# A change to a kernel

A Trainium2 kernel in Tile. Each change is traced through the code before it is run; then its result is given, and at the end why.

## The inputs

From the reference program:

~~~python
D_MODEL = 1024
BATCH = 1
SEQ = 2048
DEPTH = 1
GRID_W = 64
CTX_LEN = 256
HG_DIM = 128
HG_WIDTH = D_MODEL // 2
HG_HEADS = HG_WIDTH // HG_DIM
MLP_WIDTH = D_MODEL - HG_WIDTH
MLP_HEADS = 4
MLP_DIM = MLP_WIDTH // MLP_HEADS
MLP_CHUNK = 128
SCAN_CHUNK = 32
MIX_WIDTH = HG_WIDTH + MLP_WIDTH
PROJ_WIDTH = 5 * HG_WIDTH + 2 * MLP_WIDTH
D_FF = 2816
CONV_W = 3
EPS = 1e-6
kernel_name = "hybrid_hgrn2_gmlp_dit_prefix"
_drawn_inputs = setup_inputs
def setup_inputs(seed: int = 0) -> dict:
    key = jax.random.key(seed)
    ks = jax.random.split(key, 22)
    nrm = jax.random.normal
    L, D, F = DEPTH, D_MODEL, D_FF
    return {
        "x": nrm(ks[0], (BATCH, SEQ, D), jnp.float32),
        "c": nrm(ks[1], (BATCH, D), jnp.float32),
        "ctx": nrm(ks[2], (BATCH, CTX_LEN, D), jnp.float32),
        "c_ctx": nrm(ks[3], (D,), jnp.float32),
        "w_ada": nrm(ks[4], (L, D, 6 * D), jnp.float32) * (0.5 * D ** -0.5),
        "b_ada": nrm(ks[5], (L, 6 * D), jnp.float32) * 0.02,
        "norm_mix": 1.0 + 0.1 * nrm(ks[6], (L, D), jnp.float32),
        "norm_ffn": 1.0 + 0.1 * nrm(ks[7], (L, D), jnp.float32),
        "w_in": nrm(ks[8], (L, D, PROJ_WIDTH), jnp.float32) * D ** -0.5,
        "lb_logits_fwd": nrm(ks[9], (L, HG_WIDTH), jnp.float32),
        "lb_logits_bwd": nrm(ks[10], (L, HG_WIDTH), jnp.float32),
        "hg_norm": 1.0 + 0.1 * nrm(ks[11], (L, HG_WIDTH), jnp.float32),
        "sgu_norm_g": 1.0 + 0.1 * nrm(ks[12], (L, MLP_WIDTH), jnp.float32),
        "sgu_norm_b": 0.02 * nrm(ks[13], (L, MLP_WIDTH), jnp.float32),
        "w_spatial": nrm(ks[14], (L, MLP_HEADS, MLP_CHUNK, MLP_CHUNK), jnp.float32) * MLP_CHUNK ** -0.5,
        "b_spatial": 1.0 + 0.1 * nrm(ks[15], (L, MLP_HEADS, MLP_CHUNK), jnp.float32),
        "w_out": nrm(ks[16], (L, MIX_WIDTH, D), jnp.float32) * MIX_WIDTH ** -0.5,
        "w_up": nrm(ks[17], (L, D, 2 * F), jnp.float32) * D ** -0.5,
        "conv_w": nrm(ks[18], (L, CONV_W, CONV_W, F), jnp.float32) / CONV_W,
        "conv_b": 0.02 * nrm(ks[19], (L, F), jnp.float32),
        "w_down": nrm(ks[20], (L, F, D), jnp.float32) * F ** -0.5,
        "norm_final": 1.0 + 0.1 * nrm(ks[21], (D,), jnp.float32),
    }
def setup_inputs(seed=0):
    import zlib
    import numpy as np
    out = dict(_drawn_inputs(seed))
    spreads = {}
    factors = {'ctx': 200.0,
     'c_ctx': 123.725,
     'hg_norm': 3.737,
     'sgu_norm_g': 3.804,
     'sgu_norm_b': 25.181,
     'b_spatial': 3.641,
     'conv_b': 8.0}
    for name, (base, spread) in spreads.items():
        noise = np.random.default_rng([zlib.crc32(name.encode()), seed]).standard_normal(out[name].shape)
        drawn = base * np.exp(spread * noise) if base else spread * noise
        out[name] = __import__('jax').numpy.asarray(drawn.astype(out[name].dtype))
    for name, factor in factors.items():
        out[name] = (out[name] * factor).astype(out[name].dtype)
    return out
~~~

## The kernel

This version passes the check below. Parts that the changes do not touch are left out, as marked.

~~~python
from contextlib import ExitStack
import numpy as np
import concourse.bass as bass
from concourse import mybir
from concourse.masks import make_identity
from concourse._compat import with_exitstack
F32 = mybir.dt.float32
F32R = mybir.dt.float32r
BF16 = mybir.dt.bfloat16
U8 = mybir.dt.uint8
AF = mybir.ActivationFunctionType
ALU = mybir.AluOpType
PSUM = bass.MemoryType.PSUM
DRAM = bass.MemoryType.DRAM
P = 128
D = 1024
NK = D // P
SEQ = 2048
TH = SEQ // 2
NCH = TH // P
CTX = 256
HW = 512
NH = 4
# ... lines 24 to 29 left out
SB = 32
NB_ = LV.index(SB)
AL = 512
# ... lines 33 to 36 left out
        same = (i[:, None] // (2 * b)) == (i[None, :] // (2 * b))
        opp = (i[:, None] // b) != (i[None, :] // b)
        m.append(same & opp)
    m.append(np.eye(P, dtype=bool))
    return np.ascontiguousarray(np.stack(m, 1).reshape(P, 8 * P).astype(np.float32))
def view(t, off, dims):
    return bass.AP(t.tensor, t.offset + off, [list(t.ap[0])] + [list(d) for d in dims])
# ... lines 44 to 59 left out
def tile_trunk(ctx, tc, x, c, cx, c_ctx, w_ada, b_ada, norm_mix, norm_ffn, w_in, hg_norm, sgu_g, sgu_b,
# ... lines 61 to 63 left out
    ld = nc.sync.dma_start
    st = nc.sync.dma_start
    pin = tc.keep_in_program_order
    x = x[0]
    w_ada, w_in, w_out, w_up, w_down = w_ada[0], w_in[0], w_out[0], w_up[0], w_down[0]
    cst = ctx.enter_context(tc.tile_pool(name="cst", bufs=1))
    dr = ctx.enter_context(tc.tile_pool(name="dr", bufs=1, space=DRAM))
# ... lines 71 to 91 left out
    def rstd(pool, ss, n, scale, bias=EPS, keep=lambda i: i):
        r = pool.tile([P, 8], F32, tag="rs", name="rs", bufs=2)
        keep(G.tensor_scalar(out=r[:, :n], in0=ss, scalar1=scale, scalar2=bias, op0=ALU.mult, op1=ALU.add))
# ... lines 95 to 97 left out
    def split(hi, lo, raw, eng=None, keep=lambda i: i):
        keep(S.copy(hi, raw))
        (eng or G).tensor_sub(lo, raw, hi.bitcast(F32))
# ... lines 101 to 107 left out
        def add(self, g):
            self.tasks.append(g)
# ... lines 110 to 135 left out
    hg_q, df_q, bg_q = Pump(), Pump(), Pump()
    def slot():
        hg_q.slot()
        df_q.slot()
        bg_q.slot()
    es1, esh, esk, esw = ExitStack(), ExitStack(), ExitStack(), ExitStack()
    with es1:
        ps = es1.enter_context(tc.tile_pool(name="ps1", bufs=1, space=PSUM, reuse_waits="tile"))
        p1 = es1.enter_context(tc.tile_pool(name="p1", bufs=1, reuse_waits="tile"))
        pm = es1.enter_context(tc.tile_pool(name="pm", bufs=1, reuse_waits="tile"))
        pk = esk.enter_context(tc.tile_pool(name="pk", bufs=1, side="right", reuse_waits="tile"))
        ph = esh.enter_context(tc.tile_pool(name="ph", bufs=1, side="right", reuse_waits="tile"))
        wa = [p1.tile([P, NK, TH], F32, tag=t, name="wa", align_bytes=AL) for t in ("xl", "xh")]
        wsT = pm.tile([P, NH, P], F32, name="wsT")
        rh = pm.tile([P, NH, P], F32, name="rh")
        msk = pm.tile([P, NB_, SB], U8, name="msk")
        hf = [pm.tile([P, P], F32, name=f"hf{h}") for h in range(NH)]
        hb = [pm.tile([P, P], F32, name=f"hb{h}") for h in range(NH)]
        tb0 = [pm.tile([P, NCH], F32, name=f"tb0_{h}") for h in range(NH)]
        def bank(tag):
            return ps.tile([P, 512], F32, tag=tag, name=tag, bufs={"pj": 3, "sc": 2, "mi": 3}[tag])
        raws, turn = {"w": [0, 1, 2], "b": [1, 2]}, {"w": 0, "b": 0}
        def raw_tile(use="b"):
            turn[use] += 1
            return p1.tile([P, D], F32, tag=f"raw{raws[use][(turn[use] - 1) % len(raws[use])]}", name="raw")
        w_raw, w_free = {}, [0, 1]
        def load_raw(key):
            raw = raw_tile("w").rearrange("p (k c) -> p k c", c=P)
            ld(raw, w_in[:, key[0]:key[0] + P].rearrange("(k p) c -> p k c", p=P))
            w_raw[key] = raw
        w_late = []
        def split_w(key, late=False):
            if key not in w_raw:
                load_raw(key)
            raw, at = w_raw[key], w_free.pop(0)
            hi = p1.tile([P, NK, P], F32R, tag=f"whi{at}", name="whi", align_bytes=AL)
            lo = p1.tile([P, NK, P], F32R, tag=f"wlo{at}", name="wlo", align_bytes=AL)
            S.copy(hi, raw)
            def low():
                i = V.tensor_sub(lo, raw, hi.bitcast(F32))
                if late:
                    pin(i)
                del w_raw[key]
            w_late.append(low)
            if not late:
                split_low()
            return hi, lo, at
# ... lines 183 to 185 left out
        def put(dst, src, wait=2.5):
            hg_q.later(lambda: pin(st(dst, src)), wait)
        def x_sums():
            return pm.tile([P, 8], F32, tag="xss", name="xss", bufs=2)
        def x_square(xs, ss, i0=0, keep=pin):
            for i, xt in enumerate(xs):
                jk = pm.tile([P, D], BF16, tag="acc", name="xjk")
                keep(S.activation(jk, xt, AF.Square, accum_out=ss[:, i0 + i:i0 + i + 1]))
        def x_scale(xs, ss, keep=pin):
            r = rstd(pm, ss[:, :len(xs)], len(xs), 1.0 / D, keep=keep)
            for i, xt in enumerate(xs):
                keep(V.tensor_scalar(out=xt, in0=xt, scalar1=r[:, i:i + 1], scalar2=None, op0=ALU.mult))
# ... lines 198 to 203 left out
        def x_mod(pt, k, hi, lo, n, eng):
            fl = pm.tile([P, 512], F32, tag="sig", name="xfl", bufs=2)
            modulate(fl[:, :n], pt, 0, k, eng)
            split(hi, lo, fl[:, :n], V)
# ... lines 208 to 210 left out
        ld(cc[:, 0, :], c[0].rearrange("(p k) -> p k", k=8))
        ld(cc[:, 1, :], c_ctx.rearrange("(p k) -> p k", k=8))
        sg = pm.tile([P, 2, 8], F32, name="sg")
        wv = w_ada.rearrange("(p k) e -> p k e", k=8)
        wts, pa, nxt = {}, {}, {}
        pct = [bank("mi"), bank("mi"), bank("mi"), bank("sc")]
        xc = [raw_tile() for i in range(2)]
        acc = ph.tile([P, 2, 512], F32, tag="S", name="acc")
        cw = ph.tile([P, 8 * SB + 34], F32, tag="qs", name="cw")
# ... lines 220 to 222 left out
        def load_ada(g, qs=(0, 1)):
            for q in (qs,) if isinstance(qs, int) else qs:
                t = wa[g // 2][:, 4 * (g % 2) + 2 * q:4 * (g % 2) + 2 * q + 2, :]
                wts[g, q] = t.rearrange("p a (b e) -> p (a b) e", e=512)
                ld(wts[g, q], wv[:, 4 * q:4 * q + 4, g * 512:(g + 1) * 512])
# ... lines 228 to 236 left out
        def ada_columns(g):
# ... lines 238 to 241 left out
            cols = view(pv, 0, [[1, 2], [2, 4]])
            if g < 2:
                V.tensor_add(s1[:, :, sl], cols, view(bcol, 4 * g, [[0, 2], [1, 4]]))
            else:
                V.tensor_mul(a1[:, :, sl], cols, view(nmix, 4 * (g % 2), [[0, 2], [1, 4]]))
                V.tensor_add(a1[:, :, sl], a1[:, :, sl], view(nb, 4 * (g % 2), [[0, 2], [1, 4]]))
# ... lines 248 to 251 left out
        chl = pk.tile([P, NK, CTX], F32R, tag="F", name="ch", align_bytes=AL)
        cll = ph.tile([P, NK, CTX], F32R, tag="Q", name="cl", align_bytes=AL)
        def ctx_mods(k0):
            fls = [pm.tile([P, 512], F32, tag="sig", name="xfl", bufs=2) for i in range(2)]
            def part(i, n, eng):
                modulate(fls[i][:, n * CTX:(n + 1) * CTX], pct[k0 // 2 + i][:, n * CTX:(n + 1) * CTX], 1, k0 + 2 * i + n, eng)
            def hi(i):
                S.copy(chl[:, k0 + 2 * i:k0 + 2 * i + 2, :], fls[i].rearrange("p (k c) -> p k c", c=CTX))
            def lo(i):
                k = slice(k0 + 2 * i, k0 + 2 * i + 2)
                V.tensor_sub(cll[:, k, :], fls[i].rearrange("p (k c) -> p k c", c=CTX), chl[:, k, :].bitcast(F32))
# ... lines 263 to 270 left out
        def key_tile(tag, shape=(P, TH), dtype=F32, name="K"):
            return pk.tile(list(shape), dtype, tag=tag, name=name, bufs=3 if tag == "M" else 2, align_bytes=AL)
        xg = [ph.tile([P, D], F32, tag="vt", name="xg", bufs=2) for i in range(2)]
        xg += [ph.tile([P, D], F32, tag="sgt", name="xg"), key_tile("R", name="xg")]
        x_rows = [x[i * P:(i + 1) * P, :] for i in range(2 * NCH)]
        with tc.manual_schedule():
            load_ada(2)
            for i in range(2):
                ld(xc[i], cx[0][i * P:(i + 1) * P, :])
# ... lines 280 to 285 left out
            load_raw((0, CTX))
            load_ada(1)
            load_raw((HW, CTX))
# ... lines 289 to 302 left out
            ss = x_sums()
            x_square(xc, ss, keep=lambda i: i)
            x_scale(xc, ss, keep=lambda i: i)
            ada_products(0, 0)
            for k in range(NK):
                for i in range(2):
                    o = (k % 2) * 256 + i * P
                    T.transpose(pct[k // 2][:, o:o + P], xc[i][:, k * P:(k + 1) * P], ident)
            ada_products(0, 1)
            ada_copy(0)
            ada_columns(0)
            ada_products(3, 0)
            load_raw((2 * HW, CTX))
            for i in range(4):
                ld(xg[i], x_rows[i])
            ctx_mods(0)
            ada_products(3, 1)
            ada_copy(3)
            nxt[0, CTX] = split_w((0, CTX))
            ada_products(1, 0)
            ada_columns(3)
            opened[0, 0] = bank("pj")
            w_products(opened[0, 0][:, :CTX], nxt[0, CTX], chl, cll, slice(0, CTX), 0, 4)
            nxt[HW, CTX] = split_w((HW, CTX))
            ada_products(1, 1)
# ... lines 328 to 333 stand in the diff
            for k in range(NK):
                pt = bank("mi")
                for i in range(4):
                    pin(T.transpose(pt[:, i * P:(i + 1) * P], xs[i][:, k * P:(k + 1) * P], ident))
                sl = slice(g0 * P, g0 * P + 512)
                x_mod(pt, k, xh[:, k, sl], xl[:, k, sl], 512, S if k % 2 else V)
                if k % 2:
                    yield 1.6
# ... lines 342 to 355 stand in the diff
                if i == 3:
                    x_scale(xs, ss2)
                yield w
# ... lines 359 to 364 stand in the diff
            n = 0
            for g in range(0, NCH, 2):
                for i in range(2):
                    ld(xs[i], x_rows[NCH + g + i])
                yield 6.0
                ss = x_sums()
                x_square(xs, ss)
                x_scale(xs, ss)
                yield 6.0
                for k in range(0, NK, 2):
                    pt = bank("mi")
                    for kk in range(2):
                        for i in range(2):
                            o = kk * 256 + i * P
                            pin(T.transpose(pt[:, o:o + P], xs[i][:, (k + kk) * P:(k + kk + 1) * P], ident))
                    sp = sps[n % 2]
                    n += 1
                    for kk in range(2):
                        sl = slice(kk * 256, kk * 256 + 256)
                        x_mod(pt[:, sl], k + kk, sp[:, 0, sl], sp[:, 1, sl], 256, S)
                    for t, d in ((0, xh_d), (1, xl_d)):
                        st(d[:, k:k + 2, g * P:g * P + 256], sp[:, t, :].bitcast(F32).rearrange("p (k c) -> p k c", k=2))
                    yield 2.2
        def misc():
            mf = pm.tile([P, NB_, SB], F32, tag="gu", name="mf", bufs=2)
            for i in range(0, P, SB):
                ld(mf[i:i + SB], masks.rearrange("p (l j) -> p l j", j=P)[i:i + SB, :NB_, i:i + SB])
            V.tensor_copy(msk, mf)
            yield 1.0
            wsr = pm.tile([P, NH, P], F32, tag="nt", name="wsr", bufs=2)
            ld(wsr, w_sp[0].rearrange("h p q -> p h q"))
            bsb = pm.tile([P, NH, P], F32, tag="nt", name="bsb", bufs=2)
            ld(bsb, b_sp[0:1].broadcast_to([P, NH, P]))
            yield 5.0
            pv = bank("mi")
            for h in range(NH):
                T.transpose(pv[:, h * P:(h + 1) * P], wsr[:, h, :], ident)
            V.tensor_copy(wsT, pv.rearrange("p (h q) -> p h q", q=P))
            yield 2.5
            pv = bank("mi")
            for h in range(NH):
                T.matmul(pv[:, h * P:(h + 1) * P], ones, wsT[:, h, :], start=True, stop=True)
            for h in range(NH):
                V.scalar_tensor_tensor(out=rh[:, h, :], in0=pv[:, h * P:(h + 1) * P], scalar=sgb[:, h:h + 1],
                                       in1=bsb[:, h, :], op0=ALU.mult, op1=ALU.add)
            yield 0.0
        def conv_taps():
            cw = conv_w[0].rearrange("a b (f p) -> (a b f) p", p=P)
            for i in range(2):
                tr = raw_tile()[:99, :P]
                ld(tr, cw[i * 99:(i + 1) * 99, :])
# ... lines 416 to 419 left out
        def level_update(arr, W, B, tot, kk):
            n = W // (2 * B)
            nb = W // B
            o = view(arr, 0, [[2 * B, n], [W + B, 2], [1, B]])
            if kk:
                t = view(tot, nb + 1, [[2, n], [-(nb + 1), 2], [0, B]])
            else:
                t = view(tot, 1, [[2, n], [nb - 1, 2], [0, B]])
            V.tensor_mul(o, o, t)
        def next_tot(tot, W, B):
            nb = W // B
            od = B in (1, 4, 16, 64)
            t2 = ph.tile([P, 2 * (W // (2 if od else 4))], F32, tag=f"T{int(od)}", name="tot")
            t2 = t2[:, :nb].rearrange("p (d n) -> p d n", d=2)
            pin(V.tensor_mul(t2, tot[:, :, 0::2], tot[:, :, 1::2]))
            return t2
        def run_banks(banks, peek=None):
            keys = [(b[0], b[2]) for b in banks]
            tail = [(peek, 512)] if peek is not None else []
            for i, (col, n0, n, sink, pre) in enumerate(banks):
                if pre is not None:
                    pre()
                up = list(dict.fromkeys(keys[i:] + tail))
# ... lines 443 to 449 stand in the diff
                hiT, loT = (chl, cll) if n == CTX else (xh, xl)
                sl = slice(n0, n0 + n)
                k0 = 4 if (i, n0) in opened else 0
                pj = opened.pop((i, n0)) if k0 else bank("pj")
                for k in range(k0, NK):
                    if k and n == 512:
                        slot()
                        if k == 3:
                            split_low()
                        if k == 6 and len(up) > 2 and up[2] not in nxt and not w_raw:
                            load_raw(up[2])
                    w_products(pj[:, :n], (hi, lo), hiT, loT, sl, k, k + 1)
                sink()(n0, n, pj[:, :n])
                slot()
                if keys[i] not in keys[i + 1:]:
                    w_free.append(nxt.pop(keys[i])[2])
        def tile_banks(col, sink, W=TH, pre=None):
            return [(col, n0, min(512, W), sink, pre if n0 == 0 else None) for n0 in range(0, W, 512)]
        def sink_gate(F, K, d_t, d_k):
            def f(n0, n, pj):
                S.activation(F[:, d_t, n0:n0 + n], pj, AF.Sigmoid)
                S.activation(K[:, d_k, n0:n0 + n], pj, AF.Sigmoid, scale=-1.0)
            return f
        def sink_gate_x(F, KS, d):
            def f(n0, n, pj):
                S.activation(F[:, 1 - d, n0:n0 + n], pj, AF.Sigmoid)
                for h in range(2):
                    S.activation(view(KS[(d + h) % 2], n0 + h, [[2, n // 2]]), view(pj, h, [[2, n // 2]]), AF.Sigmoid,
                                 scale=-1.0)
            return f
        def level_keys(M, R, B, tot):
            nb = TH // B
            M2 = key_tile("M")
            if B == P // 2:
                n = TH // (2 * B)
                keep_, over = (0, [[2 * B, n], [1, B]]), (B, [[2 * B, n], [1, B]])
                S.copy(view(M2, *over), view(R, *over))
                for dst, at, o in ((M2, keep_, nb + 1), (R, over, 0)):
                    V.tensor_mul(view(dst, *at), view(M, *at), view(tot, o, [[2, n], [0, B]]))
                return M2
            n = TH // (4 * B)
            pin(S.copy(view(M2, B, [[4 * B, n], [1, 2 * B]]), view(R, B, [[4 * B, n], [1, 2 * B]])))
            for dst, off, step, o, o2 in ((M2, 0, 3 * B, nb + 1, 1 - nb), (R, B, B, 0, nb + 3)):
                at = (off, [[4 * B, n], [step, 2], [1, B]])
                V.tensor_mul(view(dst, *at), view(M, *at), view(tot, o, [[4, n], [o2, 2], [0, B]]))
            return M2
        def sink_v(vt):
            def f(n0, n, pj):
                vc = pm.tile([P, 512], F32, tag="vv", name="vv", bufs=2)
                S.copy(vc[:, :n], pj)
                def g():
                    pt = bank("mi")
                    for i in range(n // P):
                        T.transpose(pt[:, i * P:(i + 1) * P], vc[:, i * P:(i + 1) * P], ident)
                    S.copy(vt[:, n0:n0 + n], pt[:, :n])
                hg_q.later(g, 2.2)
            return f
        def ctx_state(h, F, K, vt):
            tot = F
# ... lines 509 to 515 stand in the diff
                    o = (2 * d + i) * P
                    T.transpose(pt[:, o:o + P], K[:, d, i * P:(i + 1) * P], ident)
            kt = ph.tile([P, 512], F32, tag="on", name="ckt", bufs=2)
            S.copy(kt, pt)
            yield 2.0
            pd = bank("mi")
            for d in range(2):
                for i in range(2):
                    o = (2 * d + i) * P
                    T.matmul(pd[:, o:o + P], kt[:, o:o + P], vt[:, i * P:(i + 1) * P], start=True, stop=True)
            for d, dst in ((0, hf[h]), (1, hb[h])):
                a, b = (0, 1) if d == 0 else (1, 0)
                t = ph.tile([P, P], F32, tag="cdh", name="cdh", bufs=2)
                S.copy(t, pd[:, (2 * d + a) * P:(2 * d + a + 1) * P])
                V.scalar_tensor_tensor(out=dst, in0=t, scalar=tot[:, 1 - d, b:b + 1],
                                       in1=pd[:, (2 * d + b) * P:(2 * d + b + 1) * P], op0=ALU.mult, op1=ALU.add)
            yield 0.0
        def need(q, what):
            while what not in done:
                if hg_q.soon:
                    hg_q.flush()
                    continue
                assert q.tasks
                q.step()
        def marked(g, what):
            yield from g
            done.add(what)
# ... lines 543 to 568 stand in the diff
        sg_d = [dr.tile([P, TH], F32, name=f"sg{h}") for h in range(NH)]
        def sgu(hh, h):
            z, u = {}, {}
            def both(n0):
                if n0 in z and n0 in u:
                    zt = z.pop(n0)
                    G.tensor_mul(zt, zt, u.pop(n0))
                    put(oT_d[hh][:, 4 + h, n0:n0 + 512], zt, 4.0)
            def su(n0, n, pj):
                u[n0] = pm.tile([P, 512], F32, tag="gu", name="gu", bufs=2)
                S.activation(u[n0], pj, AF.Gelu)
                both(n0)
            def sv(n0, n, pj):
                gv = pm.tile([P, 512], F32, tag="vv", name="gv", bufs=2)
                S.activation(gv, pj, AF.Gelu)
                def ln():
                    pt = bank("mi")
                    for i in range(4):
                        T.transpose(pt[:, i * P:(i + 1) * P], gv[:, i * P:(i + 1) * P], ident)
                    bs = pm.tile([P, 4, 6], F32, tag="bs", name="bs", bufs=2)
                    mv = pm.tile([P, 4, 2], F32, tag="mv", name="mv", bufs=2)
# ... lines 590 to 600 left out
                    def mix():
# ... lines 602 to 605 left out
                        V.scalar_tensor_tensor(out=nt.rearrange("p (c q) -> p c q", q=P),
                                               in0=pz.rearrange("p (c q) -> p c q", q=P), scalar=sgg[:, h:h + 1],
                                               in1=view(rh, h * P, [[0, 4], [1, P]]), op0=ALU.mult, op1=ALU.add)
                        z[n0] = nt
                        both(n0)
                    hg_q.later(rows, 3.4)
                    hg_q.later(mix, 7.0)
                hg_q.later(ln, 4.6)
            return su, sv
        def o_out(hh, h, g0, o, sg, what):
            ss = ph.tile([P, 4], F32, tag="oss", name="oss", bufs=4)
            for i in range(4):
                jk = ph.tile([P, P], BF16, tag="ojk", name="ojk", bufs=2)
                S.activation(jk, o[:, i * P:(i + 1) * P], AF.Square, accum_out=ss[:, i:i + 1])
            r = rstd(ph, ss, 4, 1.0 / P)
            def scaled():
                on = ph.tile([P, 512], F32, tag="on", name="on", bufs=2)
                V.tensor_mul(on.rearrange("p (c q) -> p c q", q=P), o.rearrange("p (c q) -> p c q", q=P),
                             view(r, 0, [[1, 4], [0, P]]))
# ... lines 625 to 634 left out
                hg_q.later(gated, 2.6)
            hg_q.later(scaled, 3.2)
# ... lines 637 to 649 left out
        def hg(hh, h, its):
            F, (M, R), qs = its["F"], its["K"], its["qs"]
            kd = ph.tile([P, TH], F32, tag="T1", name="kd")
            V.tensor_add(kd, M, R)
            Q = ph.tile([P, 2, TH], F32, tag="Q", name="Q", align_bytes=AL)
            for d in range(2):
                V.tensor_mul(Q[:, d, :], qs, F[:, d, :])
            yield 6.5
            near = ph.tile([P, NCH, SB], F32, tag="near", name="near")
            def scores(key, query, w, across, dims):
                pb = bank("sc")[:, :NCH * w].rearrange("p (c t) -> p c t", t=w)
                for c in range(NCH):
                    for i in range(0, P, SB):
# ... lines 663 to 666 left out
                        T.matmul(pb[i:i + SB, c, :], key[:, c * P + i:c * P + i + SB], view(query, off, dims),
                                 start=True, stop=True, tile_position=(0, i))
                return pb
            S.copy(near, scores(kd, qs, SB, False, [[1, SB]]))
            done.add((hh, h, "diag"))
            yield 3.6
            tot = F
            sc = None
            for l, B in enumerate(LV):
                if B == SB:
                    if hh and h:
                        need(df_q, (0, h - 1, "gated"))
                    sc = ph.tile([P, NCH, P], F32, tag="S", name="sc")
                if B < SB:
# ... lines 681 to 683 left out
                    V.copy_predicated(near, view(msk, l * SB, [[0, NCH], [1, SB]]), pb)
                else:
                    pb = scores(M, Q, B, True, [[1, B]])
                    for i in range(0, P, B):
                        t = i + B - 2 * (i % (2 * B))
                        S.copy(sc[i:i + B, :, t:t + B], pb[i:i + B])
                        if B == SB:
                            S.copy(sc[i:i + B, :, i:i + B], near[i:i + B])
# ... lines 692 to 697 left out
            if (hh, h) == (1, NH - 1):
                wo_early("F")
            kt = []
            for K in (M, R):
                kt.append(key_tile("M", name="kt"))
                for g in range(0, TH, 512):
                    pt = bank("mi")
                    for i in range(4):
                        o = g + i * P
                        T.transpose(pt[:, i * P:(i + 1) * P], K[:, o:o + P], ident)
                    S.copy(kt[-1][:, g:g + 512], pt)
            if (hh, h) == (1, NH - 1):
# ... lines 710 to 712 left out
            vt = its["vt"]
            fs = ph.tile([P, NCH + 1, P], F32, tag="fs", name="fs")
            bs_ = ph.tile([P, NCH + 1, P], F32, tag="bst", name="bs_")
            for d, dst, o in ((0, fs, 1), (1, bs_, 0)):
                for g in range(0, NCH, 4):
                    pd = bank("mi")
                    for i in range(4):
                        sl = slice((g + i) * P, (g + i + 1) * P)
                        T.matmul(pd[:, i * P:(i + 1) * P], kt[d][:, sl], vt[:, sl], start=True, stop=True)
# ... lines 722 to 731 left out
            for g in range(0, NCH, 4):
                po = bank("mi")
                for i in range(4):
# ... lines 735 to 737 left out
                    T.matmul(o, sc[:, ch, :], vt[:, sl], start=True, stop=False)
# ... lines 739 to 748 left out
            if hh:
                df_q.add(deferred(h))
        def deferred(h):
            Qb = key_tile("M", name="Qb")
            op = ph.tile([P, TH], F32, tag="S", name="op")
            bs2 = ph.tile([P, NCH + 1, P], F32, tag="bst", name="bs2")
            sg = ph.tile([P, NCH + 1, P], F32, tag="fs", name="sg0")[:, :NCH, :].rearrange("p c t -> p (c t)")
            for dst, src in ((bs2[:, :NCH, :], dh_d[h].rearrange("p (c t) -> p c t", t=P)), (Qb, qb_d[h]), (op, op_d[h]),
                             (sg, sg_d[h])):
                pin(ld(dst, src))
# ... lines 759 to 773 left out
        def wo_load(*pair):
            need(bg_q, "wo")
            for i, t in enumerate(pair):
                ld(t.bitcast(F32), wo_d[:, len(wo), i])
            wo.append(pair)
        def wo_early(tags):
            if tags == "F":
                t = pk.tile([P, 2, D], F32R, tag="F", name="wo", align_bytes=AL)
# ... lines 782 to 784 left out
        def ada_blocks():
            todo = [(e, k) for e in range(8) for k in range(0, 8, 2)]
            wts, accs = [], []
            def load(i):
                if i < len(todo):
# ... lines 790 to 792 left out
                    pin(ld(wt, w_ada[:, col:col + 512].rearrange("(p k) e -> p k e", k=8)[:, k:k + 2, :]))
                    wts.append(wt)
            def open_sum(e):
                if e < 8:
                    accs.append(pm.tile([P, 512], F32, tag="acc", name="acc"))
                    G.memset(accs[0], 0.0)
                    pin(ld(accs[0][0:1, :], b_ada[0:1, 2 * D + e * 512:2 * D + e * 512 + 512]))
# ... lines 800 to 833 left out
        def w_down_ops():
            todo = [(j, slice(n * 512, n * 512 + 512)) for n in range(2) for j in range(NF // 2)]
            raw_, g = [], None
            def load(i):
                if i < len(todo):
                    j, cl = todo[i]
                    raw_.append(raw_tile().rearrange("p (a c) -> p a c", a=2))
                    pin(ld(raw_[-1], w_down[2 * j * P:2 * (j + 1) * P, cl].rearrange("(a p) c -> p a c", p=P)))
            load(0)
            load(1)
            for i, (j, cl) in enumerate(todo):
                if j == 0:
                    g = pm.tile([P, 512], F32, tag="acc", name="g2")
                    pin(ld(g, g_d[1:2, cl].broadcast_to([P, 512])))
                    yield 4.0
                raw = raw_.pop(0)
                pin(V.tensor_mul(raw, raw, view(g, 0, [[0, 2], [1, 512]])))
# ... lines 851 to 855 left out
        def w_out_ops():
            todo = [(k, slice(n * 512, n * 512 + 512)) for n in range(2) for k in range(NK)]
            raw_, g = [], None
            def load(i):
                if i < len(todo):
                    k, cl = todo[i]
                    raw_.append(raw_tile())
                    pin(ld(raw_[-1][:, :512], w_out[k * P:(k + 1) * P, cl]))
            load(0)
            load(1)
            for i, (k, cl) in enumerate(todo):
                if k == 0:
                    g = pm.tile([P, 512], F32, tag="acc", name="g1")
                    pin(ld(g, g_d[0:1, cl].broadcast_to([P, 512])))
# ... lines 870 to 887 left out
        def head(hh, h):
            prev = (hh, h - 1) if h else (hh - 1, NH - 1)
            before = (hh, h - 2) if h > 1 else (hh - 1, NH - 2 + h)
            t = {}
            def pre_s():
                if hh and h:
                    need(hg_q, (*prev, "gated"))
                elif prev[0] >= 0:
                    need(hg_q, (*prev, "sgt"))
                t["sgt"] = ph.tile([P, TH], F32, tag="sgt", name="sgt")
            def pre_v():
                if before[0] >= 0:
                    need(hg_q, (*before, "end"))
                t["vt"] = ph.tile([P, TH], F32, tag="vt", name="vt", bufs=2)
            def pre_q():
                if prev[0] >= 0:
                    need(hg_q, (*prev, "diag"))
                t["qs"] = ph.tile([P, TH], F32, tag="qs", name="qs")
            def pre_g():
                if prev[0] >= 0:
                    need(hg_q, (*prev, "first"))
                else:
                    need(bg_q, "x1")
                    raws["w"] = [0]
                    bg_q.add(ada_blocks())
                    bg_q.add(conv_taps())
                    bg_q.add(w_down_ops())
                    bg_q.add(marked(w_out_ops(), "wo"))
                t["F"] = pk.tile([P, 2, TH], F32, tag="F", name="F", align_bytes=AL)
                t["K"] = [key_tile("M"), key_tile("R")]
            def post():
                hg_q.add(marked(hg(hh, h, t), (hh, h, "end")))
            ff = tile_banks(0 * HW + h * P, lambda: sink_gate_x(t["F"], t["K"], 0), TH, pre_g)
            fb = tile_banks(1 * HW + h * P, lambda: sink_gate_x(t["F"], t["K"], 1))
            def sink_g():
                f = silu(t["sgt"], 1.0)
                def g(n0, n, pj):
                    f(n0, n, pj)
                    if hh == 0 and n0:
                        def keep_():
                            pin(st(sg_d[h], t["sgt"]))
                            done.add((0, h, "sgt"))
                        hg_q.later(keep_, 2.5)
                return g
            return {"g": tile_banks(4 * HW + h * P, sink_g, TH, pre_s),
                    "t": tile_banks(2 * HW + h * P, lambda: sink_v(t["vt"]), TH, pre_v),
                    "q": tile_banks(3 * HW + h * P, lambda: silu(t["qs"], float(P) ** -0.5), TH, pre_q),
                    "b": [ff[0], fb[0], ff[1], fb[1]]}, post
# ... lines 936 to 942 stand in the diff
        def with_post(banks, post):
            col, n0, n, sink, pre = banks[0]
            def both():
                post()
                if pre is not None:
                    pre()
            return [(col, n0, n, sink, both)] + banks[1:]
        made, posts = {}, {}
        def part(hh, name):
            h = int(name[1])
            if name[0] in "uv":
                if (hh, h, "s") not in made:
                    made[hh, h, "s"] = sgu_banks(hh, h)
                return made[hh, h, "s"][:2] if name[0] == "v" else made[hh, h, "s"][2:]
            if (hh, h) not in made:
                made[hh, h], posts[hh, h] = head(hh, h)
            return made[hh, h][name[0]]
        def sequence(hh, names, post):
            out_ = []
            for name in names.split():
                two = [part(hh, n) for n in name.split("+")]
                out_ += with_post([b_ for pair in zip(*two) for b_ in pair], post)
                last = name == "q0" if name[1] == "0" and hh else name[0] == "b"
                post = posts[hh, int(name[1])] if last else lambda: None
            return out_, post
        xa = part(0, "g0")
        xa = [(xa[0][0], 0, 512, xa[0][3], lambda p=xa[0][4]: (need(bg_q, "x0a"), p())),
              (xa[1][0], 512, 512, xa[1][3], lambda: need(bg_q, "x0b"))]
# ... lines 971 to 977 stand in the diff
        seq += rest
        run_banks(seq, 0)
        for q in range(0, TH, 512):
            for k in range(0, NK, 2):
                ld(xh[:, k:k + 2, q:q + 512].bitcast(F32), xh_d[:, k:k + 2, q:q + 512])
                ld(xl[:, k:k + 2, q:q + 512].bitcast(F32), xl_d[:, k:k + 2, q:q + 512])
        seq, post = sequence(1, "b0 q0 t0 g0 q1 b1 t1 v0 g1 q2 b2 t2 u0 g2 q3 b3 t3 v1 g3 u1 v2 u2 v3 u3", post)
        first_o = []
        def open_wo():
            while hg_q.tasks or df_q.tasks:
                hg_q.flush()
                (hg_q if hg_q.tasks else df_q).step()
            hg_q.flush()
            bg_q.drain()
            hg_q.flush()
            esh.close()
            pw = esw.enter_context(tc.tile_pool(name="pw", bufs=1, side="right", reuse_waits="tile"))
            first_o.append(lambda: pw.tile([P, 2, NK, P], F32R, tag="o", name="o", align_bytes=AL))
            early = len(wo)
            def load():
                raw = raw_tile().rearrange("p (k c) -> p k c", c=P)
                ld(raw, oT_d[0][:, :, 0:P])
# ... lines 1000 to 1005 left out
                split(o[:, 0], o[:, 1], raw, V, pin)
                first_o.append(o)
                yield 0.0
            bg_q.add(load())
        i = len(seq) - 4
        pre0 = seq[i][4]
        def wo_hook():
            if pre0 is not None:
                pre0()
            nxt[seq[-1][0], 512] = split_w((seq[-1][0], 512))
# ... lines 1016 to 1018 left out
        bg_q.drain()
        hg_q.flush()
    esx, esp = ExitStack(), ExitStack()
    pb = ctx.enter_context(tc.tile_pool(name="pb", bufs=1, reuse_waits="tile"))
    px = esx.enter_context(tc.tile_pool(name="px", bufs=1, reuse_waits="tile"))
# ... lines 1024 to 1027 left out
    def ubank():
        return ps2.tile([P, 512], F32, tag="up", name="up", bufs=4)
# ... lines 1030 to 1039 left out
    class Unit:
# ... lines 1041 to 1044 left out
        def load_half(self, k):
            col = self.f * P + (FF if self.kind == "g" else 0)
            raw = raw_tile2(self.slots[k])
            ld(raw, w_up[k * 512:(k + 1) * 512, col:col + 2 * P].rearrange("(k p) c -> p k c", p=P))
# ... lines 1049 to 1052 left out
        def prep(self, i):
# ... lines 1054 to 1060 left out
            split(hi, lo, (a11, a12, self.s2, a11, a21, a12, a22)[i])
# ... lines 1062 to 1079 left out
        at = first[n] if n < 2 else [14 * (n // 2) + 2 * i + 3 * (n % 2) for i in range(7)]
        prods += [(at[i], u, i) for i in range(7)]
    prods = [(u, i) for _, u, i in sorted(prods, key=lambda t: t[0])]
# ... lines 1083 to 1094 left out
    with tc.tile_pool(name="po", bufs=1, reuse_waits="tile") as po:
        def second_norm(hh, g0, xs, ss, bank_, first, step):
            r = rstd(px, ss, 2, 1.0 / D)
            for i in range(2):
                V.tensor_scalar(out=xs[i], in0=xs[i], scalar1=r[:, i:i + 1], scalar2=None, op0=ALU.mult)
            yield first
            cl = slice(g0 // 2 * P, g0 // 2 * P + P)
            for k in range(4):
                pt = bank_()
                for kk in range(2):
                    for i in range(2):
                        o = kk * 256 + i * P
                        T.transpose(pt[:, o:o + P], xs[i][:, (k + 4 * kk) * P:(k + 4 * kk + 1) * P], ident)
                yf = c_tile()
                fl = yf.bitcast(F32)
                for kk, dims in ((0, [[7 * P, 2], [1, P]]), (1, [[4 * P, 2], [1, P]])):
                    kq = k + 4 * kk
                    S.activation(view(fl, kk * P, dims), pt[:, kk * 256:kk * 256 + 256].rearrange("p (i c) -> p i c", c=P),
                                 AF.Identity, bias=s2[:, kq:kq + 1], scale=a2[:, kq:kq + 1])
                V.tensor_sub(fl[:, 3:5, :], view(fl, 7 * P, [[-2 * P, 2], [1, P]]), view(fl, 0, [[7 * P, 2], [1, P]]))
# ... lines 1115 to 1123 left out
                split(hi[:, a:, :], yf[:, a:7, :], fl[:, a:7, :], V)
# ... lines 1125 to 1127 left out
        tiles = [(0, g) for g in range(NCH)] + [(1, g) for g in range(NCH)]
        nt_ = len(tiles)
        def fetch_o(t):
            hh, g = tiles[t]
            raw = raw_tile2(2 * (t % 2 == 0)).rearrange("p a b -> p (a b)").rearrange("p (k c) -> p k c", c=P)
            ld(raw, oT_d[hh][:, :, g * P:(g + 1) * P])
            return raw
        def split_o(t, raw):
            o = po.tile([P, 2, NK, P], F32R, tag="o", name="o", align_bytes=AL) if t % 2 else first_o[0]()
            split(o[:, 0], o[:, 1], raw, V, pin)
            return o
        def fetch_x(t):
            xt = raw_tile2(2 if t == nt_ - 1 else 1 + 2 * (t % 2))
            ld(xt.rearrange("p a b -> p (a b)"), x[t * P:(t + 1) * P, :])
# ... lines 1142 to 1145 left out
        xs = []
        for t, (hh, g) in enumerate(tiles):
            if g % 2 == 0:
                ss = px.tile([P, 2], F32, tag="ss", name="ss", bufs=2)
# ... lines 1150 to 1160 left out
            for n in range(2):
                for k in range(NK):
                    mm3(pd[:, n, :], o[:, 0, k, :], o[:, 1, k, :], wo[k][0][:, n * 512:(n + 1) * 512],
                        wo[k][1][:, n * 512:(n + 1) * 512], k == 0, k == NK - 1)
                    bg_q.slot()
# ... lines 1166 to 1171 left out
            S.activation(pd.rearrange("p a b -> p (a b)"), xn, AF.Square, accum_out=ss[:, g % 2:g % 2 + 1])
            if t + 1 == nt_:
                units[1].load_half(1)
            xs.append(xn)
            if g % 2:
                bg_q.drain()
                how = (ubank, 6.0, 3.0) if t + 1 < nt_ else (lambda: dbank()[:, 0, :], 9.0, 4.5)
                bg_q.add(second_norm(hh, g - 1, xs, ss, *how))
                bg_q.at = T.t
                bg_q.step()
                xs = []
# ... lines 1183 to 1188 left out
    B = [[xah[:, i] if i < NR else None, xal[:, i] if i < NR - 1 else None] for i in range(7)]
# ... lines 1190 to 1192 left out
        B[i][w] = yfar[:, n]
    def load_b(hh, i, w):
        ld(B[i][w].bitcast(F32), yd[hh][:, w, i])
# ... lines 1196 to 1199 left out
    for i in range(4):
        V.memset(view(gp[i], 0, [[(RH + 1) * RW, 2], [1, RW]]), 0.0)
        V.memset(view(gp[i], 0, [[RW, RH + 2], [RW - 1, 2]]), 0.0)
    def g_rows(hh, f, n2):
        return view(gp[f % 4], (1 + 2 * n2) * RW + 1, [[4 * RW, 4], [RW, 2], [1, GW]])
    def v_cols(hh, f, n2):
        return view(vals[hh, f], hh * GW + n2 * P, [[2 * P, 4], [1, P]])
    vals, work, tapped = {}, [], set()
    out_v, back, stores = [0], [], []
    def edge(hh, f):
        e = edges[:, f % 4]
        if hh:
            ld(e[:, 0, :], gs_d[f][:, 1, :])
            ld(e[:, 1, :], as_d[f])
        return e
    def conv(hh, f, e):
# ... lines 1216 to 1233 left out
        vt = v_tile()
        if hh == 0:
            pin(S.activation(vt[:, :TH - GW], cp[:, :TH - GW], AF.Gelu))
            S.copy(e[:, 0, :], cp[:, TH - GW:])
            S.dma_start(gs_d[f][:, 1, :], e[:, 0, :])
            pin(G.memset(vt[:, TH - GW:TH], 1.0))
        else:
            pin(S.activation(vt[:, GW:], cp, AF.Gelu))
            S.activation(e[:, 0, :], e[:, 0, :], AF.Gelu)
            pin(G.tensor_mul(vt[:, :GW], e[:, 0, :], e[:, 1, :]))
        vals[hh, f] = vt
# ... lines 1245 to 1257 left out
    def need(which, key):
        while key not in which:
            if not conv_step():
                if not back:
                    put_stores(len(prods))
                back.pop(0)
                out_v[0] -= 1
    def put_m(hh, f):
        stores.append((now[0] + 3, hh, f))
    def put_stores(n):
        while stores and stores[0][0] <= n:
            _, hh, f = stores.pop(0)
            vt = vals[hh, f]
            if hh == 0:
                pin(st(m_d[f][:, :TH - GW], vt[:, :TH - GW]))
                pin(st(as_d[f], vt[:, TH - GW:TH]))
            else:
                pin(st(m_d[f][:, TH - GW:], vt))
# ... lines 1276 to 1278 left out
    def after(u, i, p):
        hh, f, kind = u.hh, u.f, u.kind
        if i == 0:
            t = pf.tile([P, 2 * 512], F32, tag="keep", name="keep", bufs=2)
# ... lines 1283 to 1291 left out
        c, n2, add = {1: (0, 0, u.u), 4: (1, 1, u.u3), 5: (0, 1, u.u3), 6: (1, 0, u.u)}[i]
        if kind == "g":
            if f >= 4:
                need(tapped, (hh, f + c - 4))
            V.tensor_add(g_rows(hh, f + c, n2), quad(p, kind), quad(add, kind))
        else:
            need(vals, (hh, f + c))
# ... lines 1299 to 1310 left out
        if kind == "g" and i == 6:
            for ff in (f, f + 1):
                if hh == 0:
                    st(gs_d[ff][:, 0, :], gp[ff % 4][:, RH, 1:GW + 1])
                else:
                    ld(gp[ff % 4][:, 0, 1:GW + 1], gs_d[ff][:, 0, :])
# ... lines 1317 to 1340 left out
    for n, (u, i) in enumerate(((2, 4), (2, 6), (1, 4))):
        def load(n=n):
            t = raw_tile2((3, 0, 1)[n]).rearrange("p a b -> p (a b)")
            ld(t, a_src(0, 0, n))
# ... lines 1345 to 1347 left out
    for n, (u, i) in enumerate(prods):
# ... lines 1349 to 1354 left out
        for k in range(4):
            mm3(p, hi[:, k, :], lo[:, k, :], B[i][0][:, k, :], B[i][1][:, k, :], k == 0, k == 3)
            bg_q.slot()
        if n == 11:
            bg_q.drain()
# ... lines 1360 to 1369 left out
        if n == NP - 8:
            ts = [c_tile().rearrange("p a b -> p (a b)").bitcast(F32) for i in range(2)]
            wr = [ts[j // 2][:, j % 2 * 512:j % 2 * 512 + 512] for j in range(3)]
            for j in range(3):
                ld(wr[j], b_src(0, 0, j))
# ... lines 1375 to 1385 left out
    ps3 = ctx.enter_context(tc.tile_pool(name="ps3", bufs=1, space=PSUM, reuse_waits="tile"))
# ... lines 1387 to 1394 left out
    pd_ = ctx.enter_context(tc.tile_pool(name="pd", bufs=1, reuse_waits="tile"))
# ... lines 1396 to 1411 left out
    def get(t, src):
        ld(t, src)
# ... lines 1414 to 1467 left out
    def square(t, ss, scale=1.0):
        jk = pd_.tile([P, D], BF16, tag="jk", name="jk")
        S.activation(jk[:, :t.shape[-1]], t, AF.Square, scale=scale, accum_out=ss)
# ... lines 1471 to 1473 left out
        pin(V.scalar_tensor_tensor(out=t, in0=t, scalar=r, in1=nf, op0=ALU.mult, op1=ALU.mult))
# ... lines 1475 to 1484 left out
    def odd_sum(i, pd):
        o, ss = odd[i], odd_ss[i]
        pin(V.tensor_sub(o[:, 0, :], o[:, 0, :], pd))
        S.activation(pd, o[:, 0, :], AF.Square, scale=D ** -0.5, accum_out=ss[:, 0:1])
    def odd_out(i):
        o, ss = odd[i], odd_ss[i]
        r = ss[:, 2:3]
        G.tensor_add(r, ss[:, 0:1], ss[:, 1:2])
# ... lines 1493 to 1497 left out
        pin(V.scalar_tensor_tensor(out=o[:, 0, :], in0=o[:, 0, :], scalar=r, in1=nf[:, :512], op0=ALU.mult, op1=ALU.mult))
# ... lines 1499 to 1501 left out
    def sums_behind(q, i):
# ... lines 1503 to 1519 left out
        elif q == 5:
            def f():
                ss = pd_.tile([P, 2], F32, name=f"ess{i}")
                r = even_r[i] = ss[:, 1:2]
                square(flat(e), ss[:, 0:1])
                G.tensor_scalar(out=r, in0=ss[:, 0:1], scalar1=1.0 / D, scalar2=EPS, op0=ALU.mult, op1=ALU.add)
# ... lines 1526 to 1548 left out
    for n in range(3, 7 * NJ - NB):
# ... lines 1550 to 1552 left out
        if n in range(4, 4 + NCH):
            ld(flat(even[n - 4]), xn_d[n - 4])
        if n == 2 * NJ - 3:
            ld(nf, norm_final.rearrange("(o d) -> o d", o=1).broadcast_to([P, D]))
# ... lines 1557 to 1582 left out
_INS = ["x", "c", "ctx", "c_ctx", "w_ada", "b_ada", "norm_mix", "norm_ffn", "w_in", "hg_norm", "sgu_norm_g", "sgu_norm_b",
# ... lines 1584 to 1597 left out
~~~

## The check

Each version is built for the chip and then run in the instruction-level simulator with its race detector on. The run must end, and the outputs must be finite and agree with the reference within bounds. A version can fail by a data race, a semaphore race, a deadlock, NaN or inf, wrong values, a read of memory that it has not written, or a refusal by the build. The simulator fills memory that was never written with NaN and refuses most reads of bytes that still belong to an earlier tile. Tile gives a tile its slot at its first write; tiles of one tag take their slots in the order in which the code first writes them, while other ready work may be reordered; a deadlock over slots is found when the kernel is built.

## Change 1, to the kernel above

~~~diff
--- before.py
+++ after.py
@@ -328,6 +328,8 @@
             ada_copy(1)
             ada_columns(1)
             ctx_mods(4)
+            xss = x_sums()
+            x_square(xg[:2], xss, keep=lambda i: i)
         xl = p1.tile([P, NK, TH], F32R, tag="xl", name="xl", align_bytes=AL)
         xh = p1.tile([P, NK, TH], F32R, tag="xh", name="xh", align_bytes=AL)
         def x_first(g0, xs):
@@ -342,14 +344,18 @@
         done = set()
         def x_start():
             xs = [key_tile(t, name="xk") for t in "MMMR"]
-            ss, ss2 = x_sums(), x_sums()
-            for q in range(2):
-                x_square(xg[2 * q:2 * q + 2], ss, 2 * q)
-                for i in range(2 * q, 2 * q + 2):
-                    pin(ld(xs[i], x_rows[4 + i]))
-                if q:
-                    x_scale(xg, ss)
-                yield 2.0
+            ss = x_sums()
+            x_square(xg[2:], ss)
+            yield 1.0
+            x_scale(xg[:2], xss)
+            for i in (0, 1):
+                pin(ld(xs[i], x_rows[4 + i]))
+            yield 1.0
+            x_scale(xg[2:], ss)
+            for i in (2, 3):
+                pin(ld(xs[i], x_rows[4 + i]))
+            yield 1.0
+            ss2 = x_sums()
             for i, w in enumerate(x_first(0, xg)):
                 if i in (1, 2):
                     x_square(xs[2 * i - 2:2 * i], ss2, 2 * i - 2)
@@ -359,6 +365,7 @@
             done.add("x0a")
             yield 3.0
             yield from x_first(4, xs)
+            df_q.add(marked(misc(), "misc"))
         def x_second():
             xs = [key_tile("M", name="xk2") for i in range(2)]
             sps = [key_tile(t, (P, 2, 512), F32R, "sp") for t in "MR"]
@@ -443,7 +450,7 @@
                 split_low()
                 for key in up[:2]:
                     if key not in nxt:
-                        nxt[key] = split_w(key, n == 512 and key != up[0])
+                        nxt[key] = split_w(key, raws["w"] == [0] and key != up[0])
                 if len(up) > 2 and up[2] not in w_raw and up[2] not in nxt and any(k[1] == CTX for k in up[:3]):
                     load_raw(up[2])
                 hi, lo, at = nxt[keys[i]]
@@ -509,7 +516,9 @@
             for B in LV:
                 level_update(K, CTX, B, tot, True)
                 tot = next_tot(tot, CTX, B)
-            yield 9.5
+                if B in (2, 8):
+                    yield 1.5
+            yield 4.0
             pt = bank("mi")
             for d in range(2):
                 for i in range(2):
@@ -543,26 +552,26 @@
         cS = ph.tile([P, 4, CTX], F32, tag="S", name="cS")
         cf = ph.tile([P, NCH + 1, P], F32, tag="fs", name="cf")
         cb = ph.tile([P, NCH + 1, P], F32, tag="bst", name="cb")
-        sets = [(cS[:, 0:2, :], cS[:, 2:4, :], view(cb, 0, [[1, CTX]])),
+        cx_ = ph.tile([P, 2, 2, CTX], F32, tag="T1", name="cx_")
+        cn = ph.tile([P, CTX], F32, tag="near", name="cn")
+        sets = [(cx_[:, 0], cx_[:, 1], cn), (cS[:, 0:2, :], cS[:, 2:4, :], view(cb, 0, [[1, CTX]])),
                 (view(cf, 0, [[CTX, 2], [1, CTX]]), view(cf, 2 * CTX, [[CTX, 2], [1, CTX]]), view(cb, CTX, [[1, CTX]]))]
         bg_q.add(marked(x_start(), "x0b"))
-        bg_q.add(marked(misc(), "misc"))
         bg_q.add(marked(x_second(), "x1"))
         banks = []
         for h in range(NH):
-            F, K, vt = sets[h % 2]
+            F, K, vt = sets[h % 3]
             def pre(h=h):
-                if h >= 2:
-                    need(hg_q, ("ctx", h - 2))
-                if h:
-                    F, K, vt = sets[(h - 1) % 2]
-                    hg_q.add(marked(ctx_state(h - 1, F, K, vt), ("ctx", h - 1)))
+                if h == 3:
+                    need(hg_q, ("ctx", 0))
+                for i in (0, 1) if h == 2 else (2,) if h == 3 else ():
+                    hg_q.add(marked(ctx_state(i, *sets[i]), ("ctx", i)))
             banks += tile_banks(0 * HW + h * P, lambda F=F, K=K: sink_gate(F, K, 1, 0), CTX, pre)
             banks += tile_banks(1 * HW + h * P, lambda F=F, K=K: sink_gate(F, K, 0, 1), CTX)
             banks += tile_banks(2 * HW + h * P, lambda vt=vt: sink_v(vt), CTX)
         ctx_banks = banks
         def ctx_last():
-            hg_q.add(marked(ctx_state(NH - 1, *sets[1]), ("ctx", NH - 1)))
+            hg_q.add(marked(ctx_state(NH - 1, *sets[0]), ("ctx", NH - 1)))
         qb_d = [dr.tile([P, TH], F32, name=f"qb{h}") for h in range(NH)]
         op_d = [dr.tile([P, TH], F32, name=f"op{h}") for h in range(NH)]
         dh_d = [dr.tile([P, TH], F32, name=f"dh{h}") for h in range(NH)]
@@ -936,7 +945,7 @@
         def sgu_banks(hh, h):
             t = {}
             def pre():
-                need(bg_q, "misc")
+                need(df_q, "misc")
                 t["s"] = sgu(hh, h)
             cu, cv = 5 * HW + h * P, 6 * HW + h * P
             return tile_banks(cv, lambda: t["s"][1], TH, pre) + tile_banks(cu, lambda: t["s"][0])
@@ -971,7 +980,7 @@
         parts = {"c": ctx_banks, "g": xa, "v": part(0, "t0"), "q": part(0, "q0"), "s": part(0, "v0") + part(0, "u0"),
                  "t": part(0, "v1") + part(0, "u1")}
         seq = []
-        for item in "c c c c c c g c g v c v q c q s c s s c s t c t t t".split():
+        for item in "c c c c c c c c g c g v c v q c q s c s s s t t t t".split():
             seq.append(parts[item].pop(0))
         assert not any(parts.values())
         rest, post = sequence(0, "b0 g1 t1 q1 b1 g2 t2 q2 b2 g3 t3 q3 v2 b3 u2 v3+u3", ctx_last)
~~~

### Trace

1. The hunks, in order:
   - Manual schedule: `xss = x_sums()` plus `x_square(xg[:2], xss, ...)`. Tags `xss` (2 slots) and `acc`.
   - `x_start`: sums and scales by pairs. `ss` and `ss2` from tag `xss`.
   - End of `x_start`: `misc()` is added to `df_q`.
   - `run_banks`: the `late` argument becomes `raws["w"] == [0] and key != up[0]`. Tags `raw*`, `whi*`, `wlo*`.
   - `ctx_state`: extra yields after B of 2 and 8, then 4.0 instead of 9.5.
   - Context sets: new `cx_` in `ph` tag `T1`, new `cn` in `ph` tag `near`. Three sets, `h % 3`. States 0 and 1 are queued at h = 2, state 2 at h = 3. `ctx_last` uses `sets[0]`.
   - `sgu_banks`: `need(df_q, "misc")`.
   - `seq` order changes near its end.

2. Sums. The first four tiles of tag `xss` are written in the order context `ss`, `xss`, `ss`, `ss2`, over two slots. Does `ss2` take the slot of `xss` too soon? `x_scale(xg[:2], xss)` reads it through `rstd` before `ss2 = x_sums()`. The third tile follows the context `ss`, whose `x_scale(xc, ss, ...)` comes earlier in the manual schedule. No cycle. `x_square(xg[2:], ss)` fills columns 0 and 1, and `x_scale(xg[2:], ss)` reads `ss[:, :2]`. Columns match. `ss2` gets columns 0:2 and 2:4 from i = 1 and 2, before the scale at i = 3.

3. The `xg` data. `ld(xg[i], x_rows[i])` precedes the new square in the code, and the read after the load gives Tile a dependency. The junk tile `acc` is bf16 [P, D], written and then dropped. This closes.

4. `misc` in `df_q`. Can `need(df_q, "misc")` meet `assert q.tasks` with an empty queue? The `need` sits in the `pre` of the first `s` bank. The second `g` bank comes before it, with `need(bg_q, "x0b")`. `x_start` runs `df_q.add(marked(misc(), "misc"))` before its generator ends and `marked` adds `x0b`. So the task is either queued or done. `msk`, `wsT` and `rh` are written in `misc`; `hg(0, 0)`, which reads `msk`, is added after the b0 banks, behind the `s` banks. Writers come first.

5. `seq` count. New string: 8 c, then g c g v c v q c q s c s s s t t t t. That is 12 c, 2 g, 2 v, 2 q, 4 s, 4 t, or 26 items, equal to the parts. Weight slots: `w_free` holds two. At g, `up[:2]` is (g, c). At c the pair is the same. At the second g, c has been returned and v takes its slot. At the s-c-s passage, v0 and the last c hold both; after c is returned, u0 enters at the second s. `pop(0)` never meets an empty list.

6. The `late` argument. Before `pre_g` sets `raws["w"] = [0]`, every split now runs `split_low()` at once, so `lo` is written before the products that read it. After `pre_g` the condition equals the former one for 512-wide banks. The body of `split_low` is left out; its calls still stand ahead of the bank's products and at k == 3.

7. Set lifetimes at the sinks. h = 0 writes `cx_` and `cn`; h = 1 writes `cS` and half of `cb`; h = 2 writes `cf` and the other half. h = 3 uses set 0 again, after `need(hg_q, ("ctx", 0))`. `sink_v` writes `vt` through `hg_q.later`; `need` flushes that when `soon` is set. In bytes, `cx_` is 2·2·256·4 = 4096 per partition, the same as `kd`, [P, TH] F32. `near` is 8·32·4 = 1024 bytes, the same as `cn`, 256·4. No growth.

8. Tag `T1`. Who else writes it? `next_tot` has `od = B in (1, 4, 16, 64)` and `t2 = ph.tile([...], tag=f"T{int(od)}", name="tot")`. For odd levels the tag is `T1`, in the same pool `ph`, opened with `bufs=1`; neither `cx_` nor `t2` gives a `bufs`. One slot therefore serves both. Is `cx_` dead when the first `T1` total is written?

9. Run `ctx_state(0, cx_[:, 0], cx_[:, 1], cn)`. `tot = F`, inside `cx_`. At the first B of the set (1, 4, 16, 64), `level_update(K, CTX, B, tot, True)` rewrites K inside `cx_`. Then `pin(V.tensor_mul(t2, tot[:, :, 0::2], tot[:, :, 1::2]))` is the first write of `t2`, which needs the only `T1` slot. If B = 1 is in `LV`, its inputs are still `cx_[:, 0]` itself. The line that lists `LV` is left out; any of the four levels is enough, and the level tags alternate by `od`.

10. Later uses of `cx_`. The next trip, for instance B = 2, runs `V.tensor_mul(o, o, t)` with `o` a view of K in `cx_` and `t` a view of `t2`. After the loop, `T.transpose(pt[:, o:o + P], K[:, d, i * P:(i + 1) * P], ident)` reads K for two d and two i. So the release of `cx_` follows a multiply that needs `t2`, while the write of `t2` needs the release of `cx_`. Could the scheduler reorder out of it? The multiply has a data dependency on `t2`, and the transposes read what the level updates wrote. No order satisfies both.

11. Does something else free `T1`? The earlier sets lay in `S`, `fs` and `bst`, none of them a `next_tot` tag. In `hg`, `kd` is in `T1`, but its last reader is `scores(kd, qs, SB, ...)`, ahead of the level loop, so its slot is free when totals start. `cx_` has no such end. Head 3 writes `cx_` again through `sets[0]` after totals of states 0 and 1, a second form of the same cycle.

12. Other tags. `cn` in `near` is read as `vt` in the state's matmul; `hg`'s `near` is written after the context states, with no use of `cn` inside that chain. The yields in `ctx_state` only spread instructions; `tot` is the local name across them. `T0` holds the even totals and is untouched by the sets.

13. Weighing. The sums, the queue move, the weight slots and the sequence count each close on a printed line. The single-slot sharing of `T1` by `cx_` and `next_tot` does not close: it is a cycle on every schedule, met in the first context state. Slot deadlocks are found when the kernel is built, so the forecast is a deadlock there, before any value is computed.

Verdict before the run: it deadlocks (chance of passing: 4 in 100).

### Result

The version deadlocked.

~~~text
DeadlockException: Deadlock detected!
Tile tot_673 (needed by I-674, InstTensorTensor from kernel.py::441) is waiting for a slot of tag 'T1' of pool 'ph' (bufs=1); all of that tag's slots are held by cx__346.
Tile xk2_908 (needed by I-912, InstDMACopy from kernel.py::375) is waiting for a slot of tag 'M' of pool 'pk' (bufs=3); all of that tag's slots are held by xk_378, xk_379, xk_380.
Tile raw_1210 (needed by I-1211, InstDMACopy from kernel.py::164) is waiting for a slot of tag 'raw2' of pool 'p1' (bufs=1); all of that tag's slots are held by raw_918.
Tile whi_980 (needed by I-982, InstTensorCopy from kernel.py::173) is waiting for a slot of tag 'whi0' of pool 'p1' (bufs=1); all of that tag's slots are held by whi_704.
Tile raw_1308 (needed by I-1309, InstDMACopy from kernel.py::164) is waiting for a slot of tag 'raw0' of pool 'p1' (bufs=1); all of that tag's slots are held by raw_984.
Tile raw_1342 (needed by I-1343, InstDMACopy from kernel.py::164) is waiting for a slot of tag 'raw1' of pool 'p1' (bufs=1); all of that tag's slots are held by raw_1131.
Tile whi_1206 (needed by I-1208, InstTensorCopy from kernel.py::173) is waiting for a slot of tag 'whi1' of pool 'p1' (bufs=1); all of that tag's slots are held by whi_914.
If the tiles on a line above must be live at the same time, raise bufs= for their tag or give some of them another tag.
  line 1603, in kernel: with _tile.TileContext(nc) as tc:
~~~

## Trying a fix

Steps 8 to 10 found it: `tot_673` from `next_tot` waits for the one slot of `T1`, held by `cx__346`, whose later readers need that total. A repair must separate them; `on`, with two 2048-byte slots, can take the 1024-byte odd context totals without growth.

~~~diff
--- before.py
+++ after.py
@@ -437,5 +437,6 @@
             nb = W // B
             od = B in (1, 4, 16, 64)
-            t2 = ph.tile([P, 2 * (W // (2 if od else 4))], F32, tag=f"T{int(od)}", name="tot")
+            tag, bufs = ("on", 2) if od and W == CTX else (f"T{int(od)}", 1)
+            t2 = ph.tile([P, 2 * (W // (2 if od else 4))], F32, tag=tag, name="tot", bufs=bufs)
             t2 = t2[:, :nb].rearrange("p (d n) -> p d n", d=2)
             pin(V.tensor_mul(t2, tot[:, :, 0::2], tot[:, :, 1::2]))
~~~

The context totals no longer ask for `T1`, so `cx_` can stay there until state 3 ends, ahead of `kd`. In `on`, a new odd total reuses a slot whose readers precede it; `ckt` takes one slot while the last total keeps the other. No tag grows. Likely no left-out line writes `on` during the context states; a second fault that the build stop hid remains the main risk. Chance of passing: 77 in 100.

The patched version passed the check.

The run confirms that the odd context totals can leave `T1`; the patched version was not run on a chip. The patch cures the fault and undoes no hunk. It gives up some freedom: those totals now share `on` with `ckt`. "While the last total keeps the other" rests on the left-out `LV`, as the use of `on` does on other left-out lines. A tag of its own for `cx_` would be another place, at 4096 bytes per partition; no run tried it.

## Why change 1 failed

The rule is that a slot passes to a later tile of its tag only after the last access to the tile that holds it, so that access must not depend on the first write of a tile that must wait for that slot. It comes from Tile's slot handling, which the message reports. Before the change the context sets lay in tags that no total uses, and the last read of `kd` preceded the totals of `hg`.

On a chip. The build stops while the instructions are being ordered, so no program exists and nothing reaches a chip.

The trace in hindsight. Steps 8 to 10 decided it, and they hold.

Step 1 says that the `seq` order "changes near its end". It changes at the start too: two `c` items move from the later part to the front, so eight lead where six did.

Step 7 says "h = 1 writes `cS` and half of `cb`". `cb` has 9·128 = 1152 columns and each of the two sets in it takes 256 of them, which is less than a quarter.

Step 11 says head 3 writes `cx_` "after totals of states 0 and 1". `need(hg_q, ("ctx", 0))` forces only state 0 to its end; state 1 may still be unfinished.

Step 9 rested on the left-out `LV`, and the result settles that a `T1` total is requested while `cx_` is held. Step 6 rested partly on the left-out body of `split_low`. The patched version keeps all the hunks of the change and passes with them together; no run tested one alone.

To carry over. When a tile is given an existing tag, list every writer of that tag, computed tag strings included, and check that no access to a tile in a slot depends on the first write of a tile that must wait for that slot.
